# A change to a kernel

A Trainium2 kernel in Tile for eight cores. Each change is traced through the code before it is run; then its result is given, and at the end why.

## The inputs

From the reference program:

~~~python
D_MODEL = 1024
BATCH = 1
SEQ = 1024
DEPTH = 2
N_META = 16
EXPAND = 2
D_INNER = EXPAND * D_MODEL
BLOCK = 128
ROPE_THETA = 10000.0
EPS = 1e-6
NEG_INF = -1e30
MLA_HEADS = 8
MLA_Q_RANK = 384
MLA_KV_RANK = 256
MLA_NOPE = 128
MLA_ROPE = 64
MLA_QK = MLA_NOPE + MLA_ROPE
MLA_V = 128
MLA_WIDTH = MLA_HEADS * MLA_V
SWA_HEADS = 8
SWA_KV_HEADS = 2
SWA_REP = SWA_HEADS // SWA_KV_HEADS
SWA_HEAD_DIM = 128
SWA_WINDOW = 128
SWA_WIDTH = SWA_HEADS * SWA_HEAD_DIM
SWA_KV_WIDTH = SWA_KV_HEADS * SWA_HEAD_DIM
LRU_WIDTH = D_INNER
LRU_BLOCKS = 16
LRU_BLOCK_DIM = LRU_WIDTH // LRU_BLOCKS
LRU_C = 8.0
CONV_WIDTH = 4
CONV_PAD_LEFT = 2
CONV_PAD_RIGHT = 1
EVEN_SPLITS = (MLA_Q_RANK, MLA_KV_RANK, MLA_ROPE, SWA_WIDTH, SWA_KV_WIDTH, SWA_KV_WIDTH, D_INNER)
EVEN_IN = MLA_Q_RANK + MLA_KV_RANK + MLA_ROPE + SWA_WIDTH + 2 * SWA_KV_WIDTH + D_INNER
ODD_SPLITS = (LRU_WIDTH, D_INNER)
ODD_IN = LRU_WIDTH + D_INNER
N_EVEN = (DEPTH + 1) // 2
N_ODD = DEPTH // 2
~~~

The reference program's inputs, by name, type and shape, before any split over the cores:

~~~text
x: bfloat16 [1, 1024, 1024]
meta_tokens: bfloat16 [16, 1024]
norm_g: bfloat16 [2, 1024]
even_w_in: bfloat16 [1, 1024, 4288]
mla_g_q_lat: bfloat16 [1, 384]
mla_g_kv_lat: bfloat16 [1, 256]
mla_w_uq: bfloat16 [1, 384, 8, 192]
mla_w_ukv: bfloat16 [1, 256, 8, 256]
mla_g_qn: bfloat16 [1, 192]
mla_g_kn: bfloat16 [1, 192]
swa_g_qn: bfloat16 [1, 128]
swa_g_kn: bfloat16 [1, 128]
swa_sink: bfloat16 [1, 8]
even_w_out: bfloat16 [1, 2048, 1024]
odd_w_in: bfloat16 [1, 1024, 4096]
lru_conv_w: bfloat16 [1, 4, 2048]
lru_conv_b: bfloat16 [1, 2048]
lru_w_a: bfloat16 [1, 2, 16, 128, 128]
lru_b_a: bfloat16 [1, 2, 2048]
lru_w_x: bfloat16 [1, 2, 16, 128, 128]
lru_b_x: bfloat16 [1, 2, 2048]
lru_lambda: bfloat16 [1, 2, 2048]
odd_w_out: bfloat16 [1, 2048, 1024]
~~~

## The kernel

This version passes the check below. Parts that the changes do not touch are left out, as marked.

~~~python
import numpy as np
import concourse.bass as bass
from concourse import mybir
BF = mybir.dt.bfloat16
FP = mybir.dt.float32
HF = mybir.dt.float16
ACT = mybir.ActivationFunctionType
ALU = mybir.AluOpType
AX = mybir.AxisListType
W8 = ("core_a", "core_b", "hbm")
GROUPS = [list(range(8))]
T = 1040
# ... lines 13 to 33 left out
    cm, sm = cs(64)
# ... lines 35 to 43 left out
def _consts():
# ... lines 45 to 49 left out
    ones = np.ones((128, 128), np.float32)
    perm64 = np.zeros((128, 64), np.float32)
    perm64[r[:64], (r[:64] + 32) % 64] = 1
    dup = np.zeros((128, 128), np.float32)
    dup[r[:64], r[:64]] = 1
    dup[r[:64], r[:64] + 64] = 1
    sel = np.zeros((128, 128), np.float32)
    sel[64] = 192.0
    sel[96] = 192.0
    hf = np.concatenate([ident, ones, perm, perm64, dup, sel], 1).astype(np.float16)
    i = r[:, None]
    j = r[None, :]
    prev = np.where(j >= i, 0.0, -1e30)
# ... lines 63 to 69 stand in the diff
    import contextlib
    te, ve, se, gp, sy = nc.tensor, nc.vector, nc.scalar, nc.gpsimd, nc.sync
    big_np, own_np = _tables()
    con_np = _consts()
    tab_d = nc.inline_tensor(big_np, name="ropetab")
    own_d = nc.inline_tensor(own_np, name="ropeown")
    con_d = nc.inline_tensor(con_np, name="consts")
    pid = nc.partition_id()
    def after(dma, ins_):
        tc.add_manual_dep(
            dma.ins, ins_.ins.name,
            mybir.DependencyInfo(mybir.DependencyClass.Sync, mybir.DependencyReason.DATA), reason="pace")
    LNEXP = "natural_log_exp_and_others"
    with contextlib.ExitStack() as es:
        cst = es.enter_context(tc.sbuf_pool(name="cst", bufs=1))
        esp = contextlib.ExitStack()
        ps = esp.enter_context(tc.tile_pool(name="ps", bufs=1, space=bass.MemoryType.PSUM))
        def pbig(name):
            return ps.tile([128, 1024], FP, name=name, tag="big", bufs=2)
        def pmid(shape, dt=FP, name="mid"):
            return ps.tile(shape, dt, name=name, tag="mid", bufs=2)
        def psw(shape, dt=FP, name="sw"):
            return ps.tile(shape, dt, name=name, tag="sw", bufs=1)
        def psm(shape, dt=FP, name="sm"):
            return ps.tile(shape, dt, name=name, tag="sm", bufs=1)
        es0 = contextlib.ExitStack()
        p0 = es0.enter_context(tc.sbuf_pool(name="p0", bufs=1))
# ... lines 97 to 99 left out
        R_, M_ = slice(0, 1024), slice(1024, 1040)
        se.preload_act_table_set(LNEXP)
        xt = cst.tile([128, 1024], BF, name="xt")
        xm = p0.tile([16, 1024], BF, name="xm", tag="th", bufs=2)
        xm2 = cst.tile([2, 1024], BF, name="xm2")
        con = cst.tile([128, con_np.shape[1]], BF, name="con")
        rowsg = cst.tile([16, 128], BF, name="rowsg")
# ... lines 107 to 113 stand in the diff
        ve.memset(epsc[:], EPS)
# ... lines 115 to 131 stand in the diff
        def row1(r, src, n=1, lo=0, hi=128):
            sy.dma_start(out=rows1[r:r + n, lo:hi], in_=src)
        w_sp = p0.tile([128, 8, 1216], BF, name="w_sp", tag="A")
        win = ins["even_w_in"][0].rearrange("(k p) e -> p k e", p=128)
        for h in range(2):
            ks_ = slice(4 * h, 4 * h + 4)
            sy.dma_start(out=w_sp[:, ks_, 0:704], in_=win[:, ks_, 0:704])
        w_q = p0.tile([128, 8, 128], BF, name="w_q")
# ... lines 140 to 152 stand in the diff
            se.activation(out, tmp, ACT.Exp, scale=-0.5)
        zst = p0.tile([128, 1], FP, name="zst")
        zr = p0.tile([128, 1], FP, name="zr")
        zl = p0.tile([128, 1], FP, name="zl")
        mst = p0.tile([16, 1], FP, name="mst")
        mrs = p0.tile([16, 1], FP, name="mrs")
        mls = p0.tile([16, 1], FP, name="mls")
        junk = p0.tile([128, 1024], BF, name="junk", tag="mpt", bufs=2)
        junk2 = p0.tile([16, 1024], BF, name="junk2", tag="th", bufs=2)
        se.activation(junk[:], xt[:], ACT.Square, accum_out=zst[:])
        ve.tensor_tensor(junk2[:], xm[:], xm[:], ALU.mult)
        ve.tensor_reduce(mst[:], junk2[:], AX.X, ALU.add)
        rstd(zr[:], zst[:], 1024.0, zl[:])
        rstd(mrs[:], mst[:], 1024.0, mls[:])
# ... lines 167 to 170 left out
        for h in range(2):
            hs_ = slice(h * 512, h * 512 + 512)
            ve.scalar_tensor_tensor(zt[:, hs_], xt[:, hs_], zr[:, 0:1], g0b[:, hs_], ALU.mult, ALU.mult)
            zp = pmid([128, 4, 128], HF, name="zps")
            zps.append(zp)
            for k in range(4):
                kk = 4 * h + k
                te.transpose(zp[:, k], zt[:, kk * 128:(kk + 1) * 128], identh)
# ... lines 179 to 184 stand in the diff
                inc = cc.remote_dma_broadcast_einops(o, i, remote_sem=cc.sems[0], **kw)
                cc.wait_inc(cc.sems[0], inc, acquire=[o])
                return cc.last_trigger
        coll(zall[:], zsend[:], "s0", repeat="R p k f -> S p R k f")
        zm = p0.tile([16, 1024], HF, name="zm", tag="th", bufs=2)
        ve.scalar_tensor_tensor(zm[:], xm[:], mrs[:], g0b[0:16], ALU.mult, ALU.mult)
        zpm = psw([128, 8, 16], HF, name="zpm")
        for k in range(8):
            te.transpose(zpm[:, k], zm[:, k * 128:(k + 1) * 128], identh[0:16, 0:16])
        ve.tensor_copy(zc[:, :, 128:144], zpm[:])
        def ld(o, i, a=None):
            d_ = sy.dma_start(out=o, in_=i)
            after(d_, zcopy if a is None else a)
        wuq = p0.tile([128, 3, 192], BF, name="wuq")
# ... lines 199 to 212 stand in the diff
        row1(CB, ins["lru_conv_b"][0].rearrange("(j p) -> j p", p=128), 2)
        row1(BA, ins["lru_b_a"][0].rearrange("d (j p) -> (d j) p", p=128), 4)
        row1(BX, ins["lru_b_x"][0].rearrange("d (j p) -> (d j) p", p=128), 4)
        sink = p0.tile([128, 1], BF, name="sink")
        sy.dma_start(out=sink[:], in_=ins["swa_sink"][0:1, 0:1].to_broadcast([128, 1]))
        SCQ, SKV, SKP, NA = 0, 384, 640, 768
# ... lines 219 to 221 left out
        met = p0.tile([128, 8, 16], HF, name="met")
        kp2 = p0.tile([128, 2, 144], HF, name="kp2")
        cols0 = cst.tile([128, 32], FP, name="cols0")
        rps0 = psm([128, 32], BF, name="rps0")
        te.transpose(rps0[:], rows0[:], identb[0:32, 0:32])
        ve.tensor_copy(cols0[:], rps0[:])
        lps = []
        for col, nb in ((0, 3), (384, 2)):
            lp = pmid([128, nb, 144], name="lp")
# ... lines 231 to 237 left out
            lps.append(sq)
        pp = psm([64, 144], name="pp")
        for k in range(8):
            te.matmul(pp[:], w_sp[:, k, 640:704], zc[:, k], start=k == 0, stop=k == 7)
        stb = pbig("stb")
# ... lines 243 to 245 left out
        def lat_stats(i, nb, dim):
            for b in range(nb):
                te.matmul(lst[i], onesb, lps[2 * i + 1][:, b], start=b == 0, stop=b == nb - 1)
            rstd(rs[:, i], lst[i], dim, rl[:, i])
        def lat_out(i, nb, off, mb):
            lp = lps[2 * i]
# ... lines 252 to 259 stand in the diff
        lat_stats(1, 2, 256.0)
        pab = p0.tile([64, 2, 144], HF, name="pab")
        for q in range(2):
            ve.scalar_tensor_tensor(pab[:, q], pp[:], cols0[0:64, GKR:GKR + 1], town[0:64, 2 + q], ALU.mult, ALU.mult)
        pst = psw([128, 2, 144], name="pst")
        te.matmul(pst[:, 0], onesb[0:64, :], psq[:], start=True, stop=True)
        te.matmul(pst[0:64, 1], identh[0:64, 0:64], pab[:, 0], start=True, stop=False)
        te.matmul(pst[0:64, 1], perm64[0:64, :], pab[:, 1], start=False, stop=True)
        lat_out(0, 3, SCQ, 0)
        ve.tensor_copy(kp2[0:64, 0], pst[0:64, 1])
        ve.tensor_scalar(kp2[64:128, 0], pst[64:128, 0], 1.0 / 192, None, ALU.mult)
# ... lines 271 to 279 stand in the diff
            gp.tensor_scalar(wkf[:, k], wukv[:, k], cols0[:, GKL + k:GKL + k + 1], 1.0, ALU.mult, ALU.mult)
        for k in range(3):
# ... lines 282 to 291 stand in the diff
        qm = psm([128, 16], name="qm")
        for c in range(2):
            for k in range(8):
                te.matmul(qb[:, c * 512:(c + 1) * 512], w_q[:, k], zall[:, 4 * c:4 * c + 4, k, :],
                          start=k == 0, stop=k == 7)
        for k in range(8):
            te.matmul(qm[:], w_q[:, k], zc[:, k, 128:144], start=k == 0, stop=k == 7)
# ... lines 299 to 307 stand in the diff
                te.matmul(kp[:, b], w_sp[:, k, 704 + b * 128:704 + b * 128 + 128], zc[:, k],
                          start=k == 0, stop=k == 7)
        sqk = p0.tile([128, 2, 144], BF, name="sqk")
        se.activation(sqk[:], kp[:], ACT.Square)
        kst = psm([128, 2, 144], name="kst")
        vsm = p0.tile([16, 256], HF, name="vsm")
        np1 = psw([128, 256], name="np1")
        for k in range(8):
            te.matmul(np1[:], zc[:, k, 0:128], w_sp[:, k, 960:1216], start=k == 0, stop=k == 7)
        te.matmul(kst[:], onesb, sqk[:], start=True, stop=True)
        krs = p0.tile([128, 2, 144], FP, name="krs")
        krl = p0.tile([128, 2, 144], FP, name="krl")
        rstd(krs[:], kst[:], 128.0, krl[:])
        se.copy(sndB[:, SVS:SVS + 256], np1[:])
        kn_ = p0.tile([128, 2, 144], HF, name="kn_")
        ve.scalar_tensor_tensor(kn_[:], kp[:], cols0[:, SGK:SGK + 1], krs[:], ALU.mult, ALU.mult)
        kab = p0.tile([128, 2, 2, 144], HF, name="kab")
        for q in range(2):
            ve.tensor_tensor(kab[:, q], kn_[:], town[:, q:q + 1, :].to_broadcast([128, 2, 144]), ALU.mult)
        np2 = pmid([16, 256], name="np2")
        for k in range(8):
            te.matmul(np2[:], zc[:, k, 128:144], w_sp[:, k, 960:1216], start=k == 0, stop=k == 7)
        se.copy(vsm[:], np2[:])
        kro = pmid([128, 2, 144], name="kro")
        te.matmul(kro[:], identh, kab[:, 0], start=True, stop=False)
# ... lines 333 to 346 stand in the diff
            ld(w0[:, 2 * c:2 * c + 2], w0v[:, 2 * c:2 * c + 2], kcopy)
        w1r = cst.tile([128, 8, 4, 128], BF, name="w1r")
        w1v = ins["odd_w_in"][0].rearrange("(k p) e -> p k e", p=128)
        ld(w1r[:, :, 0:2], w1v[:, :, bass.ds(pid * 256, 256)].rearrange("p k (j f) -> p k j f", j=2), kcopy)
        ld(w1r[:, :, 2:4], w1v[:, :, bass.ds(pid * 256 + 2048, 256)].rearrange("p k (j f) -> p k j f", j=2), kcopy)
        wlr = cst.tile([128, 2, 2, 2, 128], BF, name="wlr")
        for q, nm in enumerate(("lru_w_a", "lru_w_x")):
# ... lines 354 to 434 stand in the diff
            n = 128 if t0 < 8 else 16
            vp = psw([128, 4, 128], name="vp")
            for t in range(t0, t0 + nt):
                for k in range(2):
                    lt = latA[:, t, SKV + k * 128:SKV + k * 128 + 128] if t < 8 else met[:, 3 + k]
                    te.matmul(vp[0:n, t - t0], lt, wkf[:, k, 128:256], start=k == 0, stop=k == 1)
            se.copy(vv[0:n, t0:t0 + nt], vp[0:n, 0:nt])
        tmg = p0.tile([128, T], HF, name="tmg")
        ve.tensor_scalar(tmg[:], tab[:, 2], cols[:, GQR:GQR + 1], None, ALU.mult)
        ve.tensor_tensor(q2T[:, R_], q2p[:], tmg[:, R_], ALU.mult)
        se.activation(sq2[0:64, R_], q2p[0:64], ACT.Square)
        se.activation(sq1[:, M_], mm_[:, 0], ACT.Square)
        se.activation(sq2[0:64, M_], mm_[0:64, 1], ACT.Square)
# ... lines 448 to 474 left out
        ve.scalar_tensor_tensor(spl[:], spl[:], 0.0, ab[:], ALU.max, ALU.add)
        ve.tensor_scalar(spl[:], spl[:], -4.0, None, ALU.mult)
        ve.tensor_scalar(bh[:], cols[:, BA:BA + 8], 0.5, None, ALU.mult)
        pv_ = nc.vector.partition_id()
        g4 = nc.vector.snap(pv_ // 4)
        ksT = p0.tile([128, T], HF, name="ksT")
        vsw = p0.tile([128, 8, 128], HF, name="vsw")
        vsmw = p0.tile([16, 128], HF, name="vsmw")
        ve.tensor_copy(ksT[:, R_].rearrange("p (r f) -> p r f", r=8), latB[:, :, bass.ds(g4 * 128 + SKS, 128)])
        ve.tensor_copy(vsw[:], latB[:, :, bass.ds(g4 * 128 + SVS, 128)])
        ve.tensor_copy(ksT[:, M_], met[:, bass.ds(g4 + 6, 1), :].rearrange("p a f -> p (a f)"))
        ve.tensor_copy(vsmw[:], vsm[:, bass.ds(g4 * 128, 128)])
        nsink = p0.tile([128, 1], FP, name="nsink")
# ... lines 488 to 500 stand in the diff
                ve.tensor_tensor(ys[m][:, t0:t0 + nt, 0:128], o.rearrange("p (s f) -> p s f", s=nt),
                                 gl[:, 0:w].rearrange("p (s f) -> p s f", s=nt), ALU.mult)
            else:
                ve.tensor_tensor(ys[m][:, :, 128:130], o.rearrange("p (s f) -> p s f", s=8),
                                 gl[:, 0:16].rearrange("p (s f) -> p s f", s=8), ALU.mult)
# ... lines 506 to 511 left out
        slv = p0.tile([128, 9], FP, name="slv")
        osb = p0.tile([128, T], FP, name="osb", tag="C")
        st = {}
# ... lines 515 to 520 left out
        def swa_s(t):
            n = 128 if t < 8 else 16
            tc0 = t * 128
            qt = qsT[:, tc0:tc0 + n]
            sc = psw([128, 400], name="sc")
            st["sc", t] = sc
            if t == 8:
                te.matmul(sc[0:n, 0:128], qt, ksT[:, 0:128], start=True, stop=False)
                te.matmul(sc[0:n, 0:128], identb[0:16, 0:16], masks[0:16, 256:384], start=False, stop=True)
                te.matmul(sc[0:n, 128:144], qt, ksT[:, M_], start=True, stop=True)
            else:
                if 0 < t < 7:
                    te.matmul(sc[:, 0:256], qt,
                              ksT[:, R_].rearrange("p (b f) -> p b f", f=128)[:, t - 1:t + 2:2, :],
                              start=True, stop=False)
                    te.matmul(sc[:, 0:256], identb, masks[:, 0:256], start=False, stop=True)
                else:
                    kb = 1 if t == 0 else 6
                    mo = 128 if t == 0 else 0
                    te.matmul(sc[:, 128:256], qt, ksT[:, kb * 128:kb * 128 + 128], start=True, stop=False)
                    te.matmul(sc[:, 128:256], identb, masks[:, mo:mo + 128], start=False, stop=True)
                te.matmul(sc[:, 256:384], qt, ksT[:, tc0:tc0 + 128], start=True, stop=True)
                te.matmul(sc[:, 384:400], qt, ksT[:, M_], start=True, stop=True)
        def swa_max(t):
            n = 128 if t < 8 else 16
            _, lo, hi, _ = kbs_of(t)
            ve.tensor_reduce(smr[0:n, t:t + 1], st["sc", t][0:n, lo:hi], AX.X, ALU.max)
            ve.tensor_scalar(snm[0:n, t:t + 1], smr[0:n, t:t + 1], nscq[0:n, t:t + 1], nsink[0:n, :], ALU.mult, ALU.min)
        def swa_exp(t):
            n = 128 if t < 8 else 16
            _, lo, hi, _ = kbs_of(t)
            pt = p0.tile([128, 400], HF, name="spt", tag="spt", bufs=2)
            st["pt", t] = pt
            se.activation(pt[0:n, lo:hi], st["sc", t][0:n, lo:hi], ACT.Exp, bias=snm[0:n, t:t + 1],
                          scale=scq[0:n, t:t + 1], accum_out=sl_[0:n, t:t + 1])
        def swa_tr(t):
            n = 128 if t < 8 else 16
            kbs, _, _, mcol = kbs_of(t)
            nk = len(kbs)
            pt = st["pt", t]
            ptp = psm([128, 8, 128], HF, name="ptp")
            st["ptp", t] = ptp
            for i, (co, kb) in enumerate(kbs):
                te.transpose(ptp[:, i, 0:n], pt[0:n, co:co + 128], identh[0:n, 0:n])
# ... lines 565 to 570 stand in the diff
            n = 128 if t < 8 else 16
            kbs, _, _, _ = kbs_of(t)
            pts = st["pts", t]
            op_ = st["ptp", t][:, 4:6].rearrange("p a f -> p (a f)").bitcast(FP)
            for i, (co, kb) in enumerate(kbs):
# ... lines 576 to 590 stand in the diff
        nmx = p0.tile([128, 9], FP, name="nmx")
        lsum = p0.tile([128, 3, 9], FP, name="lsum")
        pT = p0.tile([128, 9, T], HF, name="pT", tag="A")
        pm_all = p0.tile([128, 9, 16], HF, name="pm_all")
        ve.memset(nmx[:], 0.0)
        ve.memset(lsum[:], 0.5)
        def mla_meta():
            smm = pmid([128, 9, 16], name="smm")
            for t in range(9):
                n = 128 if t < 8 else 16
                te.matmul(smm[0:n, t], q1T[:, t * 128:t * 128 + n], k1T[:, M_], start=True, stop=False)
                te.matmul(smm[0:n, t], q2T[:, t * 128:t * 128 + n], k2T[:, M_], start=False, stop=True)
            ve.memset(sms[:], 0.0)
# ... lines 604 to 607 left out
        def mla_s(t):
            n = 128 if t < 8 else 16
            ts_ = slice(t * 128, t * 128 + n)
            sb_ = pbig("ms")
            st["sb", t] = sb_
            for c in range(2):
                te.matmul(sb_[0:n, CS[c]], q1T[:, ts_], k1T[:, CS[c]], start=True, stop=False)
            for c in range(2):
                te.matmul(sb_[0:n, CS[c]], q2T[:, ts_], k2T[:, CS[c]], start=False, stop=True)
        def mla_max(t):
            n = 128 if t < 8 else 16
            ve.tensor_reduce(mxr[0:n, t:t + 1], st["sb", t][0:n], AX.X, ALU.max)
            ve.scalar_tensor_tensor(nmx[0:n, t:t + 1], mxr[0:n, t:t + 1], mxm[0:n, t:t + 1], nscm[0:n, t:t + 1],
                                    ALU.max, ALU.mult)
        def mla_exp(t):
            n = 128 if t < 8 else 16
            pt = p0.tile([128, 1024], HF, name="mpt", tag="mpt", bufs=2)
            st["mpt", t] = pt
            se.activation(pt[0:n], st["sb", t][0:n], ACT.Exp, bias=nmx[0:n, t:t + 1], scale=scm[0:n, t:t + 1],
                          accum_out=lsum[0:n, 0, t:t + 1])
        def mla_tr(t):
            n = 128 if t < 8 else 16
            ts_ = slice(t * 128, t * 128 + n)
            tp = pmid([128, 8, 128], HF, name="mtp")
# ... lines 632 to 663 stand in the diff
            gb = st["gb", m]
            for k in range(8):
                te.matmul(gb[:, CS[c]], w_g[:, k, m], zall[:, 4 * c:4 * c + 4, k, :], start=k == 0, stop=k == 7)
            th = p0.tile([128, 512], HF, name="thh", tag="thh", bufs=2)
            se.activation(th[:], gb[:, CS[c]], ACT.Tanh, scale=0.5)
            ve.scalar_tensor_tensor(gs[:, m, CS[c]], th[:], 1.0, gb[:, CS[c]], ALU.add, ALU.mult)
        def gate_meta():
            gm = pmid([128, 2, 16], name="gm")
            for m in range(2):
                for k in range(8):
                    te.matmul(gm[:, m], w_g[:, k, m], zc[:, k, 128:144], start=k == 0, stop=k == 7)
            th = p0.tile([128, 2, 16], HF, name="thm")
# ... lines 676 to 726 stand in the diff
        esp.close()
        ps = es.enter_context(tc.tile_pool(name="ps1", bufs=1, space=bass.MemoryType.PSUM))
        def pbig(name):
            return ps.tile([128, 1024], FP, name=name, tag="big", bufs=2)
        def pmid(shape, dt=FP, name="mid"):
            return ps.tile(shape, dt, name=name, tag="mid", bufs=3)
        def psm(shape, dt=FP, name="sm"):
            return ps.tile(shape, dt, name=name, tag="sm", bufs=1)
        colsg = cst.tile([128, 16], FP, name="colsg")
        rpsg = psm([128, 16], BF, name="rpsg")
        te.transpose(rpsg[:], rowsg[:], identb[0:16, 0:16])
# ... lines 738 to 746 left out
        for k0 in (0, 3, 6):
            nk = min(3, 8 - k0)
# ... lines 749 to 758 left out
        for k0, nk, hp in hps:
# ... lines 760 to 787 left out
        def proj1(b, name):
            pb = pbig(name)
# ... lines 790 to 798 left out
        for j in range(2):
# ... lines 800 to 816 left out
            for d in range(2):
                ths = []
                for q in range(2):
# ... lines 820 to 824 left out
                    th = p1.tile([128, T], HF, name="thl", tag="thl%d" % q, bufs=2)
# ... lines 826 to 848 left out
        for j in range(2):
            gb, gm = proj1(2 + j, "g1")
            th = p1.tile([128, 1024], HF, name="thg", tag="thg", bufs=2)
# ... lines 852 to 873 left out
        sy.dma_start(out=outs[0][0].rearrange("(r p) f -> p r f", p=128), in_=fall[:])
        es1.close()
~~~

## The check

Each version is built for the chip and then run in the instruction-level simulator with its race detector on. The run must end, and the outputs must be finite and agree with the reference within bounds. A version can fail by a data race, a semaphore race, a deadlock, NaN or inf, wrong values, a read of memory that it has not written, or a refusal by the build. The simulator fills memory that was never written with NaN and refuses most reads of bytes that still belong to an earlier tile. Tile gives a tile its slot at its first write; tiles of one tag take their slots in the order in which the code first writes them, while other ready work may be reordered; a deadlock over slots is found when the kernel is built. The race detector takes semaphore waits and drains, with what follows from them, as order. Queue order serves between TensorE's matmuls and transposes, except in the row-tile case below; on another engine it does not order a compute instruction's write after an earlier compute instruction's read, whatever the distance. It also counts as data races, when nothing orders them, two engines on one PSUM bank and 32-partition quadrant, reads included; two matmuls from different row tiles of one tiling mode into one bank and quadrant; and two Pool instructions in which different Q7 cores both read or both write the same 16 partitions, the cores being counted from each operand's start partition. A wait on an engine's compute instruction covers its earlier compute instructions. Most reads of SBUF or PSUM bytes last written under another tensor's name are refused, padding included.

## Change 1, to the kernel above

~~~diff
--- before.py
+++ after.py
@@ -63,7 +63,8 @@
     nxt = np.where(j <= i, 0.0, -1e30)
     mm = np.where(j <= 112 + i, 0.0, -1e30)
     bf = np.concatenate([ident, ones, prev, nxt, mm], 1).astype(ml_dtypes.bfloat16)
-    u = np.concatenate([hf[:, 0:256].view(np.uint16), bf.view(np.uint16), hf[:, 256:].view(np.uint16)], 1)
+    u = np.concatenate([hf[:, 0:256].view(np.uint16), hf[:, 384:448].view(np.uint16), bf.view(np.uint16),
+                        hf[:, 256:384].view(np.uint16), hf[:, 448:].view(np.uint16)], 1)
     return u.view(ml_dtypes.bfloat16)
 def kernel(tc, ins, outs):
     nc = tc.nc
@@ -107,7 +108,7 @@
         rows0 = cst.tile([32, 128], BF, name="rows0")
         rows1 = cst.tile([64, 128], BF, name="rows1")
         g0b = p0.tile([128, 1024], BF, name="g0b", tag="qraw")
-        wrm = p0.tile([128, 512], BF, name="wrm", tag="gl", bufs=2)
+        wrm = p0.tile([128, 512], BF, name="wrm", tag="warm")
         ve.memset(wrm[:], 0.0)
         ve.memset(rows0[:], 0.0)
         epsc = cst.tile([128, 1], FP, name="epsc")
@@ -115,17 +116,17 @@
         gp.memset(rows1[:], 0.0)
         sy.dma_start(out=xt[:], in_=ins["x"][0])
         se.dma_start(out=xm[:], in_=ins["meta_tokens"][:, :])
-        sy.dma_start(out=con[:, 0:512], in_=con_d[:, 0:512])
+        sy.dma_start(out=con[:, 0:576], in_=con_d[:, 0:576])
         se.dma_start(out=g0b[:], in_=ins["norm_g"][0:1, :].to_broadcast([128, 1024]))
-        conh0 = con[:, 0:256].bitcast(HF)
-        identh, onesh = conh0[:, 0:128], conh0[:, 128:256]
-        identb, onesb = con[:, 256:384], con[:, 384:512]
-        masks = con[:, 512:896]
-        conh = con[:, 896:].bitcast(HF)
-        permh, perm64, duph, selh = conh[:, 0:128], conh[:, 128:192], conh[:, 192:320], conh[:, 320:448]
+        conh0 = con[:, 0:320].bitcast(HF)
+        identh, onesh, perm64 = conh0[:, 0:128], conh0[:, 128:256], conh0[:, 256:320]
+        identb, onesb = con[:, 320:448], con[:, 448:576]
+        masks = con[:, 576:960]
+        conh = con[:, 960:].bitcast(HF)
+        permh, duph, selh = conh[:, 0:128], conh[:, 128:256], conh[:, 256:384]
         G1 = 8
-        GQL, GKL, GKR, SGK = 0, 3, 5, 6
-        GQN, GQR, GKN, SGQ = 0, 1, 2, 3
+        GQL, GKL, GKR, SGK, SGQ = 0, 3, 5, 6, 7
+        GQN, GQR, GKN = 0, 1, 2
         CW, CB, BA, BX, LAM = 4, 12, 14, 18, 22
         def row0(r, src, n=1, w=128):
             se.dma_start(out=rows0[r:r + n, 0:w], in_=src)
@@ -140,13 +141,16 @@
         sy.dma_start(out=w_q[:], in_=win[:, :, bass.ds(pid * 128 + 704, 128)])
         row0(GKR, ins["mla_g_kn"][:, 128:192], 1, 64)
         row0(SGK, ins["swa_g_kn"][:, :])
+        row0(SGQ, ins["swa_g_qn"][:, :])
         row0(GQL, ins["mla_g_q_lat"][0].rearrange("(k p) -> k p", p=128), 3)
         row0(GKL, ins["mla_g_kv_lat"][0].rearrange("(k p) -> k p", p=128), 2)
         town = p0.tile([128, 4, 144], HF, name="town")
         sy.dma_start(out=town[:], in_=own_d[bass.ds(pid, 1)].rearrange("o p a f -> (o p) a f"))
         wps = pbig("wps")
-        for i in range(14):
-            te.matmul(wps[:, 0:512], wrm[:, 0:128], wrm[:], start=True, stop=True)
+        def warm(n):
+            for _ in range(n):
+                te.matmul(wps[:, 0:512], wrm[:, 0:128], wrm[:], start=True, stop=True)
+        warm(14)
         def rstd(out, in_, d, tmp):
             p = in_.shape[0]
             se.activation(tmp, in_, ACT.Ln, bias=epsc[0:p, :], scale=1.0 / d)
@@ -179,6 +183,7 @@
         for h in range(2):
             zcopy = ve.tensor_copy(zsend[:, 4 * h:4 * h + 4], zps[h][:])
             se.copy(zc[:, 4 * h:4 * h + 4, 0:128], zps[h][:])
+        warm(9)
         zall = p0.tile([128, 8, 8, 128], HF, name="zall")
         def coll(o, i, stream, **kw):
             with tc.collective(replica_groups=GROUPS, shared_outs=[o], sems=1, stream=stream) as cc:
@@ -199,14 +204,12 @@
         ld(wuq[:], ins["mla_w_uq"][0, :, 0, :].rearrange("(k p) e -> p k e", p=128))
         wukv = p0.tile([128, 2, 256], BF, name="wukv")
         ld(wukv[:], ins["mla_w_ukv"][0, :, 0, :].rearrange("(k p) e -> p k e", p=128))
-        ld(w_sp[:, :, 704:1216], win[:, :, 1728:2240])
-        ld(con[:, 512:], con_d[:, 512:])
+        ld(con[:, 576:], con_d[:, 576:])
         row1(GQN, ins["mla_g_qn"][:, 0:128])
         row1(GQR, ins["mla_g_qn"][:, 128:192], 1, 0, 64)
         row1(GQR, ins["mla_g_qn"][:, 160:192], 1, 64, 96)
         row1(GQR, ins["mla_g_qn"][:, 128:160], 1, 96, 128)
         row1(GKN, ins["mla_g_kn"][:, 0:128])
-        row1(SGQ, ins["swa_g_qn"][:, :])
         sy.dma_start(out=rowsg[:], in_=ins["norm_g"][:, :].rearrange("l (k p) -> (l k) p", p=128))
         row1(LAM, ins["lru_lambda"][0].rearrange("d (j p) -> (d j) p", p=128), 4)
         row1(CW, ins["lru_conv_w"][0].rearrange("t (j p) -> (t j) p", p=128), 8)
@@ -252,8 +255,8 @@
             r3 = rs[:, i:i + 1]
             ve.tensor_tensor(sndA[:, off:off + nb * 128].rearrange("p (b f) -> p b f", b=nb), lp[:, :, 0:128],
                              r3[:, :, 0:128].to_broadcast([128, nb, 128]), ALU.mult)
-            ve.tensor_tensor(met[:, mb:mb + nb], lp[:, :, 128:144],
-                             r3[:, :, 128:144].to_broadcast([128, nb, 16]), ALU.mult)
+            return ve.tensor_tensor(met[:, mb:mb + nb], lp[:, :, 128:144],
+                                    r3[:, :, 128:144].to_broadcast([128, nb, 16]), ALU.mult)
         lat_stats(0, 3, 384.0)
         psq = p0.tile([64, 144], BF, name="psq")
         se.activation(psq[:], pp[:], ACT.Square)
@@ -271,9 +274,16 @@
         ve.scalar_tensor_tensor(kp2[96:128, 0], pst[96:128, 0], 1.0 / 192, kp2[96:128, 0], ALU.mult, ALU.subtract)
         ve.tensor_copy(sndA[:, SKP:SKP + 128], kp2[:, 0, 0:128])
         ve.tensor_copy(met[:, 5], kp2[:, 0, 128:144])
-        lat_out(1, 2, SKV, 3)
+        acopy = lat_out(1, 2, SKV, 3)
+        warm(10)
         latA = p0.tile([128, 8, NA], HF, name="latA")
         coll(latA[:], sndA[:], "s1", repeat="R p f -> S p R f")
+        ld(w_sp[:, :, 704:1216], win[:, :, 1728:2240], acopy)
+        tab = p0.tile([128, 3, T], HF, name="tab", tag="C")
+        ld(tab[:], tab_d[:, :, :], acopy)
+        w_g = p0.tile([128, 8, 2, 128], BF, name="w_g", tag="wg")
+        for m in range(2):
+            ld(w_g[:, :, m], win[:, :, bass.ds(pid * 128 + 2240 + 1024 * m, 128)], acopy)
         wuf = p0.tile([128, 3, 256], HF, name="wuf")
         wkf = p0.tile([128, 2, 256], HF, name="wkf")
         for k in range(2):
@@ -282,10 +292,6 @@
             gp.tensor_scalar(wuf[:, k, 0:192], wuq[:, k], cols0[:, GQL + k:GQL + k + 1], 1.0, ALU.mult, ALU.mult)
         gp.tensor_copy(wuf[:, :, 192:224], wuf[:, :, 160:192])
         gp.tensor_copy(wuf[:, :, 224:256], wuf[:, :, 128:160])
-        cols = cst.tile([128, 64], FP, name="cols")
-        rps1 = psm([128, 64], BF, name="rps1")
-        te.transpose(rps1[:], rows1[:], identb[0:64, 0:64])
-        ve.tensor_copy(cols[:], rps1[:])
         sqq = p0.tile([128, T], BF, name="sqq", tag="sqt", bufs=2)
         qraw = p0.tile([128, T], HF, name="qraw", tag="qraw")
         qb = pbig("qb")
@@ -299,9 +305,88 @@
         for c in range(2):
             cs_ = slice(c * 512, c * 512 + 512)
             se.activation(sqq[:, cs_], qb[:, cs_], ACT.Square)
-            ve.tensor_scalar(qraw[:, cs_], qb[:, cs_], cols[:, SGQ:SGQ + 1], None, ALU.mult)
+            ve.tensor_scalar(qraw[:, cs_], qb[:, cs_], cols0[:, SGQ:SGQ + 1], None, ALU.mult)
         se.activation(sqq[:, M_], qm[:], ACT.Square)
-        ve.tensor_scalar(qraw[:, M_], qm[:], cols[:, SGQ:SGQ + 1], None, ALU.mult)
+        ve.tensor_scalar(qraw[:, M_], qm[:], cols0[:, SGQ:SGQ + 1], None, ALU.mult)
+        cols = cst.tile([128, 64], FP, name="cols")
+        rps1 = psm([128, 64], BF, name="rps1")
+        te.transpose(rps1[:], rows1[:], identb[0:64, 0:64])
+        ve.tensor_copy(cols[:], rps1[:])
+        def qstats(out, sqs):
+            ve.memset(out[:], 1.0)
+            for t in range(9):
+                n = 128 if t < 8 else 16
+                for i, (s_, pr) in enumerate(sqs):
+                    te.matmul(out[0:n, t:t + 1], s_[0:pr, t * 128:t * 128 + n], onesb[0:pr, 0:1],
+                              start=i == 0, stop=i == len(sqs) - 1)
+        def qscale(nsc, sc, ss, d):
+            tmp = p0.tile([128, 9], FP, name="qsl", tag="qsl", bufs=2)
+            rstd(sc[:], ss[:], float(d), tmp[:])
+            ve.tensor_scalar(nsc[:], sc[:], -float(d) ** -0.5, None, ALU.mult)
+            ve.tensor_scalar(sc[:], sc[:], float(d) ** -0.5, None, ALU.mult)
+        ssq = psm([128, 9], name="ssq")
+        qstats(ssq, [(sqq, 128)])
+        scq = p0.tile([128, 9], FP, name="scq")
+        nscq = p0.tile([128, 9], FP, name="nscq")
+        qscale(nscq, scq, ssq, 128)
+        mm_ = psm([128, 5, 16], name="mm_")
+        k1p = pbig("k1p")
+        for c in range(2):
+            for k in range(2):
+                te.matmul(k1p[:, c * 512:c * 512 + 512], wkf[:, k, 0:128],
+                          latA[:, 4 * c:4 * c + 4, SKV + k * 128:SKV + k * 128 + 128], start=k == 0, stop=k == 1)
+        for k in range(2):
+            te.matmul(mm_[:, 2], wkf[:, k, 0:128], met[:, 3 + k], start=k == 0, stop=k == 1)
+        te.matmul(mm_[:, 3], duph, met[:, 5], start=True, stop=True)
+        ksq = p0.tile([128, T], BF, name="ksq", tag="sqt", bufs=2)
+        rkb = p0.tile([128, T], FP, name="rkb", tag="D")
+        rkl = p0.tile([128, T], FP, name="rkl")
+        k1T = p0.tile([128, T], HF, name="k1T")
+        k2T = p0.tile([128, T], HF, name="k2T")
+        q1T = p0.tile([128, T], HF, name="q1T")
+        q2T = p0.tile([128, T], HF, name="q2T")
+        sq1 = p0.tile([128, T], BF, name="sq1", tag="sqt", bufs=2)
+        sq2 = p0.tile([128, T], BF, name="sq2", tag="th", bufs=2)
+        CS = (slice(0, 512), slice(512, 1024))
+        for c in range(2):
+            se.activation(ksq[:, CS[c]], k1p[:, CS[c]], ACT.Square)
+        se.activation(ksq[:, M_], mm_[:, 2], ACT.Square)
+        def uq(i, co):
+            pb = pbig("uq")
+            for c in range(2):
+                for k in range(3):
+                    te.matmul(pb[:, CS[c]], wuf[:, k, co:co + 128],
+                              latA[:, 4 * c:4 * c + 4, k * 128:k * 128 + 128], start=k == 0, stop=k == 2)
+            for k in range(3):
+                te.matmul(mm_[:, i], wuf[:, k, co:co + 128], met[:, k], start=k == 0, stop=k == 2)
+            return pb
+        q1p = uq(0, 0)
+        rkp = [pmid([128, 512], name="rkp") for c in range(2)]
+        for c in range(2):
+            te.matmul(rkp[c][:], onesb, ksq[:, CS[c]], start=True, stop=False)
+            te.matmul(rkp[c][:], selh, latA[:, 4 * c:4 * c + 4, SKP:SKP + 128], start=False, stop=True)
+        te.matmul(mm_[:, 4], onesb, ksq[:, M_], start=True, stop=False)
+        te.matmul(mm_[:, 4], selh, met[:, 5], start=False, stop=True)
+        for c in range(2):
+            se.activation(rkl[:, CS[c]], rkp[c][:], ACT.Ln, bias=epsc[:], scale=1.0 / 192)
+        se.activation(rkl[:, M_], mm_[:, 4], ACT.Ln, bias=epsc[:], scale=1.0 / 192)
+        for c in range(2):
+            se.activation(rkb[:, CS[c]], rkl[:, CS[c]], ACT.Exp, scale=-0.5)
+        se.activation(rkb[:, M_], rkl[:, M_], ACT.Exp, scale=-0.5)
+        ve.tensor_scalar(q1T[:, R_], q1p[:], cols[:, GQN:GQN + 1], None, ALU.mult)
+        se.activation(sq1[:, R_], q1p[:], ACT.Square)
+        k2p = []
+        for c in range(2):
+            k2 = pmid([128, 512], name="k2p")
+            k2p.append(k2)
+            te.matmul(k2[:], duph, latA[:, 4 * c:4 * c + 4, SKP:SKP + 128], start=True, stop=True)
+        for c in range(2):
+            ve.scalar_tensor_tensor(k1T[:, CS[c]], k1p[:, CS[c]], cols[:, GKN:GKN + 1], rkb[:, CS[c]], ALU.mult, ALU.mult)
+        q2p = uq(1, 128)
+        for c in range(2):
+            ve.tensor_tensor(k2T[:, CS[c]], k2p[c][:], rkb[:, CS[c]], ALU.mult)
+        ve.scalar_tensor_tensor(k1T[:, M_], mm_[:, 2], cols[:, GKN:GKN + 1], rkb[:, M_], ALU.mult, ALU.mult)
+        ve.tensor_tensor(k2T[:, M_], mm_[:, 3], rkb[:, M_], ALU.mult)
         kp = pmid([128, 2, 144], name="kp")
         for b in range(2):
             for k in range(8):
@@ -333,14 +418,8 @@
         te.matmul(kro[:], permh, kab[:, 1], start=False, stop=True)
         kcopy = ve.tensor_copy(sndB[:, SKS:SKS + 256].rearrange("p (b f) -> p b f", b=2), kro[:, :, 0:128])
         ve.tensor_copy(met[:, 6:8], kro[:, :, 128:144])
-        tab = p0.tile([128, 3, T], HF, name="tab", tag="C")
-        ld(tab[:, 0:2], tab_d[:, 0:2, :])
         latB = p0.tile([128, 8, NB], HF, name="latB")
         coll(latB[:], sndB[:], "s2", repeat="R p f -> S p R f")
-        w_g = p0.tile([128, 8, 2, 128], BF, name="w_g", tag="wg")
-        for m in range(2):
-            ld(w_g[:, :, m], win[:, :, bass.ds(pid * 128 + 2240 + 1024 * m, 128)], kcopy)
-        ld(tab[:, 2], tab_d[:, 2, :], kcopy)
         w0 = cst.tile([128, 16, 1024], BF, name="w0")
         w0v = ins["even_w_out"][0].rearrange("(k p) f -> p k f", p=128)
         for c in range(8):
@@ -354,81 +433,6 @@
             for d in range(2):
                 ld(wlr[:, q, d], ins[nm][0, d].rearrange("j p e -> p j e"), kcopy)
         ld(xm2[:], ins["meta_tokens"][bass.ds(pid * 2, 2), :], kcopy)
-        def qstats(out, sqs):
-            ve.memset(out[:], 1.0)
-            for t in range(9):
-                n = 128 if t < 8 else 16
-                for i, (s_, pr) in enumerate(sqs):
-                    te.matmul(out[0:n, t:t + 1], s_[0:pr, t * 128:t * 128 + n], onesb[0:pr, 0:1],
-                              start=i == 0, stop=i == len(sqs) - 1)
-        def qscale(nsc, sc, ss, d):
-            tmp = p0.tile([128, 9], FP, name="qsl", tag="qsl", bufs=2)
-            rstd(sc[:], ss[:], float(d), tmp[:])
-            ve.tensor_scalar(nsc[:], sc[:], -float(d) ** -0.5, None, ALU.mult)
-            ve.tensor_scalar(sc[:], sc[:], float(d) ** -0.5, None, ALU.mult)
-        ssq = psm([128, 9], name="ssq")
-        qstats(ssq, [(sqq, 128)])
-        scq = p0.tile([128, 9], FP, name="scq")
-        nscq = p0.tile([128, 9], FP, name="nscq")
-        qscale(nscq, scq, ssq, 128)
-        mm_ = psm([128, 5, 16], name="mm_")
-        k1p = pbig("k1p")
-        for c in range(2):
-            for k in range(2):
-                te.matmul(k1p[:, c * 512:c * 512 + 512], wkf[:, k, 0:128],
-                          latA[:, 4 * c:4 * c + 4, SKV + k * 128:SKV + k * 128 + 128], start=k == 0, stop=k == 1)
-        for k in range(2):
-            te.matmul(mm_[:, 2], wkf[:, k, 0:128], met[:, 3 + k], start=k == 0, stop=k == 1)
-        te.matmul(mm_[:, 3], duph, met[:, 5], start=True, stop=True)
-        ksq = p0.tile([128, T], BF, name="ksq", tag="sqt", bufs=2)
-        rkb = p0.tile([128, T], FP, name="rkb", tag="D")
-        rkl = p0.tile([128, T], FP, name="rkl")
-        k1T = p0.tile([128, T], HF, name="k1T")
-        k2T = p0.tile([128, T], HF, name="k2T")
-        q1T = p0.tile([128, T], HF, name="q1T")
-        q2T = p0.tile([128, T], HF, name="q2T")
-        sq1 = p0.tile([128, T], BF, name="sq1", tag="sqt", bufs=2)
-        sq2 = p0.tile([128, T], BF, name="sq2", tag="th", bufs=2)
-        CS = (slice(0, 512), slice(512, 1024))
-        for c in range(2):
-            se.activation(ksq[:, CS[c]], k1p[:, CS[c]], ACT.Square)
-        se.activation(ksq[:, M_], mm_[:, 2], ACT.Square)
-        def uq(i, co):
-            pb = pbig("uq")
-            for c in range(2):
-                for k in range(3):
-                    te.matmul(pb[:, CS[c]], wuf[:, k, co:co + 128],
-                              latA[:, 4 * c:4 * c + 4, k * 128:k * 128 + 128], start=k == 0, stop=k == 2)
-            for k in range(3):
-                te.matmul(mm_[:, i], wuf[:, k, co:co + 128], met[:, k], start=k == 0, stop=k == 2)
-            return pb
-        q1p = uq(0, 0)
-        rkp = [pmid([128, 512], name="rkp") for c in range(2)]
-        for c in range(2):
-            te.matmul(rkp[c][:], onesb, ksq[:, CS[c]], start=True, stop=False)
-            te.matmul(rkp[c][:], selh, latA[:, 4 * c:4 * c + 4, SKP:SKP + 128], start=False, stop=True)
-        te.matmul(mm_[:, 4], onesb, ksq[:, M_], start=True, stop=False)
-        te.matmul(mm_[:, 4], selh, met[:, 5], start=False, stop=True)
-        for c in range(2):
-            se.activation(rkl[:, CS[c]], rkp[c][:], ACT.Ln, bias=epsc[:], scale=1.0 / 192)
-        se.activation(rkl[:, M_], mm_[:, 4], ACT.Ln, bias=epsc[:], scale=1.0 / 192)
-        for c in range(2):
-            se.activation(rkb[:, CS[c]], rkl[:, CS[c]], ACT.Exp, scale=-0.5)
-        se.activation(rkb[:, M_], rkl[:, M_], ACT.Exp, scale=-0.5)
-        ve.tensor_scalar(q1T[:, R_], q1p[:], cols[:, GQN:GQN + 1], None, ALU.mult)
-        se.activation(sq1[:, R_], q1p[:], ACT.Square)
-        k2p = []
-        for c in range(2):
-            k2 = pmid([128, 512], name="k2p")
-            k2p.append(k2)
-            te.matmul(k2[:], duph, latA[:, 4 * c:4 * c + 4, SKP:SKP + 128], start=True, stop=True)
-        for c in range(2):
-            ve.scalar_tensor_tensor(k1T[:, CS[c]], k1p[:, CS[c]], cols[:, GKN:GKN + 1], rkb[:, CS[c]], ALU.mult, ALU.mult)
-        q2p = uq(1, 128)
-        for c in range(2):
-            ve.tensor_tensor(k2T[:, CS[c]], k2p[c][:], rkb[:, CS[c]], ALU.mult)
-        ve.scalar_tensor_tensor(k1T[:, M_], mm_[:, 2], cols[:, GKN:GKN + 1], rkb[:, M_], ALU.mult, ALU.mult)
-        ve.tensor_tensor(k2T[:, M_], mm_[:, 3], rkb[:, M_], ALU.mult)
         vv = p0.tile([128, 9, 128], HF, name="vv")
         for t0 in (0, 4, 8):
             nt = 4 if t0 < 8 else 1
@@ -488,13 +492,17 @@
         ve.tensor_scalar(nsink[:], sink[:], -1.0, None, ALU.mult)
         ys = [cst.tile([128, 8, 130], BF, name="ys%d" % m) for m in range(2)]
         gs = p0.tile([128, 2, T], HF, name="gs")
-        def epi(m, t0, nt, linv, o, lb):
+        def epi_a(t0, nt, linv):
             n = 128 if t0 < 8 else 16
             dg = p0.tile([128, 4, 128], HF, name="dg", tag="dg", bufs=2)
             ve.tensor_tensor(dg[0:n, 0:nt, 0:n], identh[0:n, 0:n].unsqueeze(1).to_broadcast([n, nt, n]),
                              linv[0:n, t0:t0 + nt].unsqueeze(2).to_broadcast([n, nt, n]), ALU.mult)
-            w = nt * n
-            te.matmul(lb[:, 0:w], onesh[0:n, :], dg[0:n, 0:nt, 0:n], start=True, stop=True)
+            return dg
+        def epi_b(t0, nt, dg, lb):
+            n = 128 if t0 < 8 else 16
+            te.matmul(lb[:, 0:nt * n], onesh[0:n, :], dg[0:n, 0:nt, 0:n], start=True, stop=True)
+        def epi_c(m, t0, nt, o, lb):
+            w = nt * (128 if t0 < 8 else 16)
             gl = p0.tile([128, 512], HF, name="gl", tag="gl", bufs=2)
             ve.scalar_tensor_tensor(gl[:, 0:w], lb[:, 0:w], 0.5, gs[:, m, t0 * 128:t0 * 128 + w], ALU.mult, ALU.mult)
             if t0 < 8:
@@ -565,6 +573,7 @@
             te.transpose(ptp[0:16, 3, 0:n], pt[0:n, mcol:mcol + 16], identh[0:n, 0:n])
             pts = p0.tile([128, 4, 128], HF, name="pts", tag="pts", bufs=2)
             st["pts", t] = pts
+            st["trc", t] = nk
             ve.tensor_copy(pts[:, 0:nk, 0:n], ptp[:, 0:nk, 0:n])
             ve.tensor_copy(pts[0:16, 3, 0:n], ptp[0:16, 3, 0:n])
         def swa_pv(t):
@@ -576,15 +585,20 @@
                 te.matmul(op_[:, 0:n], vsw[:, kb], pts[:, i, 0:n], start=i == 0, stop=False)
             te.matmul(op_[:, 0:n], vsmw[:], pts[0:16, 3, 0:n], start=False, stop=True)
             se.copy(osb[:, t * 128:t * 128 + n], op_[:, 0:n])
-        def swa_end():
+        def swa_end0():
             ve.tensor_scalar(ssk[:], snm[:], nsink[:], None, ALU.subtract)
             se.activation(ssk[:], ssk[:], ACT.Exp)
+        def swa_end1():
             ve.tensor_tensor(slv[:], sl_[:], ssk[:], ALU.add)
             ve.reciprocal(slv[:], slv[:])
-            for t0 in (0, 4, 8):
-                nt = 4 if t0 < 8 else 1
-                w = nt * (128 if t0 < 8 else 16)
-                epi(1, t0, nt, slv, osb[:, t0 * 128:t0 * 128 + w], psm([128, 512], name="lbs"))
+            st["sdg"] = epi_a(0, 4, slv), epi_a(4, 4, slv)
+        def swa_end2(t0):
+            nt = 4 if t0 < 8 else 1
+            w = nt * (128 if t0 < 8 else 16)
+            dg = st["sdg"][t0 // 4] if t0 < 8 else epi_a(8, 1, slv)
+            lb = psw([128, 512], name="lbs")
+            epi_b(t0, nt, dg, lb)
+            epi_c(1, t0, nt, osb[:, t0 * 128:t0 * 128 + w], lb)
         sms = p0.tile([128, 9, 16], FP, name="sms")
         mxm = p0.tile([128, 9], FP, name="mxm")
         mxr = p0.tile([128, 9], FP, name="mxr")
@@ -632,32 +646,40 @@
             for kb in range(8):
                 te.transpose(tp[:, kb, 0:n], st["mpt", t][0:n, kb * 128:kb * 128 + 128], identh[0:n, 0:n])
             ve.tensor_copy(pT[:, 0:4, ts_], tp[:, 0:4, 0:n])
-            se.copy(pT[:, 4:8, ts_], tp[:, 4:8, 0:n])
+            st["tp", t] = tp
+        def mla_hi(t):
+            n = 128 if t < 8 else 16
+            se.copy(pT[:, 4:8, t * 128:t * 128 + n], st["tp", t][:, 4:8, 0:n])
         def grp(t0):
             return (16, 1) if t0 == 8 else (128, 2)
-        def mla_pv1(t0):
+        def grp_a(t0):
+            n, nt = grp(t0)
+            g_ = slice(t0, t0 + nt)
+            ve.tensor_tensor(sms[0:n, g_], sms[0:n, g_], nmx[0:n, g_].unsqueeze(2).to_broadcast([n, nt, 16]), ALU.add)
+            se.activation(pm_all[0:n, g_], sms[0:n, g_], ACT.Exp)
+        def grp_b(t0):
             n, nt = grp(t0)
             w = n * nt
             g_ = slice(t0, t0 + nt)
             cs_ = slice(t0 * 128, t0 * 128 + w)
-            ve.tensor_tensor(sms[0:n, g_], sms[0:n, g_], nmx[0:n, g_].unsqueeze(2).to_broadcast([n, nt, 16]), ALU.add)
-            se.activation(pm_all[0:n, g_], sms[0:n, g_], ACT.Exp)
-            ve.tensor_reduce(lsum[0:n, 1, g_], pm_all[0:n, g_], AX.X, ALU.add)
             tpm = pmid([16, 4, 128], HF, name="tpm")
             for t in range(t0, t0 + nt):
                 te.transpose(tpm[:, t - t0, 0:n], pm_all[0:n, t], identh[0:n, 0:n])
-            ve.tensor_copy(pT[0:16, 8, cs_].rearrange("p (a f) -> p a f", a=nt), tpm[:, 0:nt, 0:n])
+            ve.tensor_reduce(lsum[0:n, 1, g_], pm_all[0:n, g_], AX.X, ALU.add)
             ve.tensor_tensor(lsum[0:n, 2, g_], lsum[0:n, 0, g_], lsum[0:n, 1, g_], ALU.add)
             ve.reciprocal(lsum[0:n, 2, g_], lsum[0:n, 2, g_])
-        def mla_pv2(t0):
+            ve.tensor_copy(pT[0:16, 8, cs_].rearrange("p (a f) -> p a f", a=nt), tpm[:, 0:nt, 0:n])
+            st["dg", t0] = epi_a(t0, nt, lsum[:, 2])
+        def grp_c(t0):
             n, nt = grp(t0)
             w = n * nt
             cs_ = slice(t0 * 128, t0 * 128 + w)
-            op_ = pmid([128, 256], name="opm")
+            op_ = pmid([128, 512], name="opm")
+            epi_b(t0, nt, st["dg", t0], op_[:, 256:512])
             for kb in range(8):
                 te.matmul(op_[:, 0:w], vv[:, kb], pT[:, kb, cs_], start=kb == 0, stop=False)
             te.matmul(op_[:, 0:w], vv[0:16, 8], pT[0:16, 8, cs_], start=False, stop=True)
-            epi(0, t0, nt, lsum[:, 2], op_[:, 0:w], psw([128, 512], name="lbm"))
+            epi_c(0, t0, nt, op_[:, 0:w], op_[:, 256:512])
         def gate(m, c):
             if c == 0:
                 st["gb", m] = pbig("gb")
@@ -676,51 +698,61 @@
             se.activation(th[:], gm[:], ACT.Tanh, scale=0.5)
             ve.scalar_tensor_tensor(gs[:, :, M_], th[:], 1.0, gm[:], ALU.add, ALU.mult)
         yr = [cst.tile([128, 8, 130], BF, name="yr%d" % m) for m in range(2)]
+        def swa_step(j, mid):
+            if 0 < j <= 9:
+                swa_pv(j - 1)
+            if j < 8:
+                swa_s(j + 1)
+                swa_max(j + 1)
+            mid()
+            if j < 9:
+                swa_tr(j)
+            if j < 8:
+                swa_exp(j + 1)
         swa_s(0)
         swa_max(0)
         swa_exp(0)
-        fill = [lambda: gate(0, 0), lambda: gate(0, 1), lambda: gate(1, 0), lambda: gate(1, 1)]
         for j in range(4):
-            fill[j]()
-            swa_tr(j)
-            swa_s(j + 1)
-            swa_max(j + 1)
-            swa_exp(j + 1)
-            swa_pv(j)
+            swa_step(j, lambda: gate(j // 2, j % 2))
         gate_meta()
         mla_meta()
         order = [8, 0, 1, 2, 3, 4, 5, 6, 7]
-        mla_s(8)
-        mla_max(8)
-        mla_exp(8)
-        j = 4
+        for t in order[0:2]:
+            mla_s(t)
+            mla_max(t)
+        mla_exp(order[0])
+        grp_a(8)
         for i, t in enumerate(order):
-            if i < 8:
-                mla_s(order[i + 1])
-                mla_max(order[i + 1])
-            if j < 8:
-                swa_tr(j)
-                swa_s(j + 1)
-            mla_tr(t)
-            if i < 8:
-                mla_exp(order[i + 1])
-            if j < 8:
-                swa_max(j + 1)
-                swa_exp(j + 1)
-                swa_pv(j)
-            elif j == 8:
-                swa_tr(8)
-                swa_pv(8)
-            elif j == 9:
-                swa_end()
+            def mid():
+                if i < 8:
+                    mla_exp(order[i + 1])
+                mla_tr(t)
+                if i < 7:
+                    mla_s(order[i + 2])
+                    mla_max(order[i + 2])
+                mla_hi(t)
+            swa_step(4 + i, mid)
+            if i == 0:
+                grp_b(8)
+            elif i == 1:
+                grp_c(8)
+            elif i % 2 == 0:
+                grp_b(t - 1)
+            elif i > 2:
+                grp_c(t - 2)
+            if i % 2 == 1 and i < 8:
+                grp_a(t)
+            if i == 5:
+                swa_end0()
+            elif i == 6:
+                swa_end1()
+                swa_end2(0)
+            elif i == 7:
+                swa_end2(4)
+                swa_end2(8)
                 coll(yr[1][:], ys[1][:], "s0", rearrange="R p S f -> S p R f")
-            j += 1
-            if t == 8:
-                mla_pv1(8)
-                mla_pv2(8)
-            elif t in (1, 3, 5, 7):
-                mla_pv1(t - 1)
-                mla_pv2(t - 1)
+        se.preload_act_table_set(LNEXP)
+        grp_c(6)
         esm.close()
         coll(yr[0][:], ys[0][:], "s1", rearrange="R p S f -> S p R f")
         es0.close()
~~~

### Trace

1. The hunks in diff order.
 - `_consts`: column order of `u`; `con` slices and the first load widen to 576.
 - `wrm`: from tag "gl" to tag "warm".
 - `SGQ`: from `rows1` row 3 to `rows0` row 7.
 - `warm(n)`: 14, then 9, then 10 matmuls into `wps` (tag "big").
 - `lat_out` returns an instruction; loads of `w_sp[:, :, 704:1216]`, `tab` and `w_g` are paced by `acopy`.
 - `ssq`, `mm_`, `k1p`, `rkp`, `k2p` and both `uq` calls move ahead of `kp`, `kst`, `np1`, `kro` (tags "sm", "mid", "big", "sqt").
 - `epi` splits in three (tag "dg" held longer); `swa_end` splits; `lbs` moves from "sm" to "sw"; `lbm` goes into columns 256:512 of `opm`.
 - The attention loop is repipelined; `mla_hi`, `grp_a/b/c` and `swa_step` are new, and a table preload is added.

2. Constants. `hf` has ident 0:128, ones 128:256, perm 256:384, perm64 384:448, dup 448:576, sel 576:704. The new `u` gives ident, ones and perm64 (320), then `bf` (640: ident, ones and three masks), then perm, dup and sel (384). So `identb` is 320:448, `onesb` 448:576, masks 576:960, and `conh` from 960 has perm 0:128, dup 128:256, sel 256:384. All slices agree. The first load of 0:576 covers `perm64`, which `pst` reads early; `ld(con[:, 576:])` covers the rest.

3. `SGQ` = 7: `rows0` has 32 rows and row 7 is not taken (GKR 5, SGK 6, GKL 3:5). `row0(SGQ, ...)` precedes the transpose to `cols0`, and both `qraw` operations now read `cols0`. `rows1` row 3 stays at its memset zero. Whether a left-out line reads `cols[:, SGQ]` cannot be seen.

4. `warm`. Does a later warm matmul write a slot that has passed on? "big" has two slots: `wps`, `stb`, then `qb`. All 33 warm matmuls stand before `qb`'s first write, so none of them writes a slot that has passed on to `qb`. `wrm` now has its own tag, so `gl` cannot contend for it. Growth is 1024 bytes per partition; the total cannot be formed.

5. Paced loads. `acopy` is the `met` multiply inside `lat_out(1, 2, SKV, 3)`, which depends only on earlier work. `w_sp` 704:1216 is read first by `kp`, after its load. `tab` now loads whole, no longer partly behind `kcopy`. Tag "C" passes to `osb` only at `swa_pv(0)`, after the printed `tab` use in `tmg`.

6. Tag "sm", one slot. The code order of first writes is now `qm`, `rps1`, `ssq`, `mm_`, `kst`. But `mm_` is read after `kst` in the code: `se.activation(sq1[:, M_], mm_[:, 0], ...)` and `se.activation(sq2[0:64, M_], mm_[0:64, 1], ...)`. Can `kst` wait for readers that wait for `kst`? Those readers need the `mm_` matmuls from `uq(0, 0)` and `uq(1, 128)`, both before `kst`, plus `sq1` and `sq2`. They write no PSUM. `sq1` takes a "sqt" slot that `qstats` on `sqq` frees earlier; `sq2` uses "th", whose earlier tiles are finished. Other `mm_` readers may stand in left-out lines 448 to 474; from the printed `tmg` they would need `tab` and `cols`, neither of which hangs on `kst` now. Had `tab[:, 2]` stayed behind `kcopy`, a cycle could have formed, since `kcopy` follows from `kst`; `ld(tab[:], tab_d[:, :, :], acopy)` removes that edge. So the reading work is ready and can be reordered ahead of `kst`. There is a delay, not a data cycle.

7. The other moved tiles. "big": `qb`, `k1p`, `q1p` (after `qb`'s readers), `q2p` (after the `k1T` operations, which need `rkb`, hence `rkp`). "mid": two `lp`, two `rkp`, two `k2p`, then `kp`, `np2`, `kro`. `rkp` is freed by the Ln reads, `k2p` by the `k2T` operations. `kp` stays until `kn_`, which needs `kst`; `np2` takes the other slot. No reader of `mm_` needs a "mid" slot. "sqt": `sqq`, `ksq`, `sq1`, as before.

8. `swa_step` by hand. Before the loop: s, max, exp of 0. j=0: s(1), max(1), gate, tr(0), exp(1). j=4: pv(3), s(5), max(5), mid, tr(4), exp(5). j=8: pv(7), mid, tr(8). j=9: pv(8). `sc` (one slot) is freed by exp(j) before s(j+1); `ptp` is freed by pv(j-1) before tr(j). The exponentials finish at i=3 and `osb` at i=5, before `swa_end1` at i=6.

9. The MLA loop. Before it: s and max of 8 and 0, exp(8), `grp_a(8)`. i=0: exp(0), tr(8), s(1), max(1), hi(8), `grp_b(8)`. i=1: exp(1), tr(0), s(2), `grp_c(8)`, `grp_a(0)`, which needs `nmx` of 0 and 1, both written. i=2: `grp_b(0)` needs exp(1), done. i=3: `grp_c(0)`, `grp_a(2)`. i=7: `grp_c(4)`, `grp_a(6)` with `nmx` 7 from i=6. i=8: `grp_b(6)`, and `grp_c(6)` after the loop. Groups 8, 0, 2, 4, 6 each run once. s(order[i+2]) stops at i=6, index 8. "big" alternates: s(1) takes the slot that exp(8) freed.

10. "dg", two slots. Writes: group 8 (i=0), 0 (i=2), 2 (i=4), 4 (i=6), then `epi_a(0, 4, slv)` and `epi_a(4, 4, slv)` at i=6. Three are live there: group 4 is read only by `grp_c(4)` at i=7. Does `epi_a(4, 4, slv)` block that reader? `grp_c(4)` needs `opm` in "mid". The order there is tp(5), tpm(4), tp(6), opm. tp(6) takes tp(5)'s slot, freed by a Vector copy and `mla_hi(5)`; opm takes tpm's, freed by the `pT[0:16, 8, cs_]` copy, which stands before `st["dg", t0] = epi_a(...)`. TensorE's earlier work at i=7, tr(6), needs exp(6) from i=6. Nothing waits on Vector work after the blocked write, and the `epi_b` of `swa_end2(0)` at i=6, which reads the `dg` of `epi_a(0, 4, slv)` and stands ahead of `grp_c(4)` on TensorE, runs and frees the slot. `epi_a(8, 1, slv)` and group 6 then follow `epi_b` reads that stand earlier. No cycle.

11. `opm`, one bank of 512 fp32. `epi_b` writes 256:512 with start=True and stop=True, then the group starts in 0:w. The Trainium skill's PSUM page says `first_mm` clears the written bits of the whole bank and not the data. As issued, the scale group is complete before the accumulation starts, so its values survive and no open sum is cut. Both go to TensorE, where queue order serves. `epi_c` reads only one PSUM tensor per Vector instruction: `lb` with `gs`, then `o` with `gl`. That respects the page's limit of one PSUM tensor input.

12. Banks: "big" 4, "mid" 2, "sw" 1, "sm" 1, total 8, unchanged. `lbs` is [128, 512] fp32, one bank, after the last `sc`. In `mla_tr` and `mla_hi` Vector and Scalar read one bank, but one tile, so Tile orders them. `grp_a` writes `pm_all` before `grp_b` transposes it. `st["trc", t]` is never used.

13. The collective on `yr[1]` follows `swa_end2(8)` at i=7, so all of `ys[1]` is written; `yr[0]` follows `grp_c(6)`. The added table preload stands after the last Exp of the loop, and changes no operand.

14. Weighing: no printed fault remains. The riskiest new access is `kst` claiming the single "sm" slot while `mm_` has later readers; it closes because those readers depend on no `kst` result, helped by `ld(tab[:], tab_d[:, :, :], acopy)`. Next is the third live `dg`, closed by the `epi_b` of `swa_end2(0)`. The remaining doubt is a build-time slot deadlock through left-out readers of `mm_`. The forecast is a pass.

Verdict before the run: it passes the check (chance of passing: 77 in 100).

### Result

The version deadlocked.

~~~text
concourse.bass_interp.DeadlockException: Deadlock detected!
Tile kst_503 (needed by I-514, InstMatmult from kernel.py::402) is waiting for a slot of tag 'sm' of pool 'ps' (bufs=1); all of that tag's slots are held by mm__417.
If the tiles on a line above must be live at the same time, raise bufs= for their tag or give some of them another tag.
Core 0, ins I-517, InstActivation from kernel.py::156 deadlocked waiting for instruction I-514, InstMatmult from kernel.py::402 to complete in instruction I-517
Core 0, ins I-518, InstActivation from kernel.py::157 deadlocked waiting for instruction I-517, InstActivation from kernel.py::156 to complete in instruction I-518
Core 0, ins I-519, InstTensorCopy from kernel.py::406 deadlocked waiting for instruction I-518, InstActivation from kernel.py::157 to start in instruction I-519
Core 0, ins I-521, InstTensorScalarPtr from kernel.py::408 deadlocked waiting for instruction I-518, InstActivation from kernel.py::157 to complete in instruction I-521
Core 0, ins I-523, InstTensorTensor from kernel.py::411 deadlocked waiting for instruction I-521, InstTensorScalarPtr from kernel.py::408 to complete in instruction I-523
Core 0, ins I-524, InstTensorTensor from kernel.py::411 deadlocked waiting for instruction I-521, InstTensorScalarPtr from kernel.py::408 to complete in instruction I-524
Core 0, ins I-524, InstTensorTensor from kernel.py::411 deadlocked waiting for instruction I-523, InstTensorTensor from kernel.py::411 to start in instruction I-524
Core 0, ins I-526, InstMatmult from kernel.py::414 deadlocked waiting for instruction I-514, InstMatmult from kernel.py::402 to start in instruction I-526
Core 0, ins I-527, InstMatmult from kernel.py::414 deadlocked waiting for instruction I-526, InstMatmult from kernel.py::414 to start in instruction I-527
Core 0, ins I-528, InstMatmult from kernel.py::414 deadlocked waiting for inst
~~~

## Trying a fix

The message says that `kst_503`, needed by I-514 at line 402, waits for the one "sm" slot, held by `mm__417`. Step 6 saw this pair, but its reordering does not happen. The change moved `mm_ = psm([128, 5, 16], name="mm_")` ahead of `kst`, while its `sq1[:, M_]` and `sq2[0:64, M_]` Scalar reads still follow `kst`. I-517 and I-518 (156, 157) are the Ln and Exp of `krs`; I-519 (406), the Scalar copy of `np1`, waits only for I-518 to start. So Scalar's later squares stay behind I-517, which needs I-514, which needs their release. The text is cut at I-528. `kst` needs a slot that is free there: "big" has the one of `q1p`, whose printed readers stand before. "sw" holds `np1`, copied only after I-518; a second "sm" slot would be a ninth bank.

~~~diff
--- before.py
+++ after.py
@@ -395,5 +395,5 @@
         sqk = p0.tile([128, 2, 144], BF, name="sqk")
         se.activation(sqk[:], kp[:], ACT.Square)
-        kst = psm([128, 2, 144], name="kst")
+        kst = ps.tile([128, 2, 144], FP, name="kst", tag="big", bufs=2)
         vsm = p0.tile([16, 256], HF, name="vsm")
         np1 = psw([128, 256], name="np1")
~~~

"big" is now written by `q1p`, `q2p`, `kst`; `kst` takes the slot of `q1p` after `q1T` and `sq1` read it, and frees it at the Ln. Its 288 fp32 fit one bank, and the total stays at eight. `mm_` keeps "sm" until its later readers are done. With each engine in code order, "mid", "sw", "sqt" and "dg" also close. Risks are left-out readers and a fault in the repipelined loop that the deadlock hid, so a pass is likely but not sure. Chance of passing: 82 in 100.

The patched version passed the check.

The pass confirms that taking `kst` out of "sm" cures the deadlock and that the repipelined loop hid no second fault from this check; the patched version was not run on a chip. The change is kept whole. `kst` now waits for the readers of `q1p`, and the next "big" tile may wait for its Ln. "sw" would likely also serve if the copy of `np1` stood before `kst`; no run tried that.

## Why change 1 failed

The deciding rule comes from the stated slot rule and from the waits "to start" in the message: a one-slot tile cannot be claimed ahead of its holder's last reader when that reader stands on a list which the claim blocks. The printed part of the message does not name the late squares; that they stand behind I-517 is read from the code order and from the same kind of wait at I-519, and left-out readers of `mm_` may be held too. Before the change `kst` was written and read before `mm_` existed, so the late squares had nothing of `kst` in front of them that still lacked a slot.

On a chip. The build stops while the instructions are being ordered, so no program exists and nothing reaches a chip.

The trace in hindsight. Step 6 went wrong. It found the pair and the two late reads, then closed with "So the reading work is ready and can be reordered ahead of `kst`. There is a delay, not a data cycle." That reordering may happen was taken as a guarantee that it would. Step 6 checked the data of the late squares and the slots of `sq1` and `sq2`, but not what stands before those squares on the Scalar engine.

Step 10 did test its third `dg` by what stands behind a blocked write on the same engine; step 6 did not apply that test to the two `se` reads.

Step 14 repeats the error and credits `ld(tab[:], tab_d[:, :, :], acopy)` with helping. That load does not bear on this cycle, since neither printed late read uses `tab`. The patched version keeps the load and the late reads as they are, and moves `kst` alone.

To carry over. When a block is moved so that a tile of a bufs=1 tag is written before another tile of that tag, check that every read of the first stands in code before the second's first write. A later read is not a fault in itself, but it can close a cycle, even with its data ready, when earlier work on its engine waits for the second tile, directly or through other engines.
